# A change to a kernel

A Trainium2 kernel in raw Bass for eight cores. Each change is traced through the code before it is run; then its result is given, and at the end why.

## The inputs

From the reference program:

~~~python
D_MODEL = 1024
BATCH = 8
SEQ = 4096
DEPTH = 1
CHUNK = 64
EPS = 1e-6
POOL_WIDTH = D_MODEL
POOL_WINDOWS = (2, 4, 8, 16)
POOL_GROUPS = len(POOL_WINDOWS)
POOL_GROUP_DIM = POOL_WIDTH // POOL_GROUPS
GLA_HEADS = 4
GLA_KEY_DIM = D_MODEL // 2
GLA_VAL_DIM = D_MODEL
GLA_HEAD_K = GLA_KEY_DIM // GLA_HEADS
GLA_HEAD_V = GLA_VAL_DIM // GLA_HEADS
GLA_GATE_RANK = 16
GLA_GATE_NORMALIZER = 16.0
SPLITS = (
    POOL_WIDTH,
    POOL_WIDTH,
    GLA_KEY_DIM,
    GLA_KEY_DIM,
    GLA_VAL_DIM,
    GLA_VAL_DIM,
    GLA_GATE_RANK,
    D_MODEL,
    D_MODEL,
)
IN_WIDTH = sum(SPLITS)
SPLIT_POINTS = tuple(int(v) for v in np.cumsum(SPLITS)[:-1])
def setup_inputs(seed: int = 0) -> dict:
    key = jax.random.key(seed)
    ks = jax.random.split(key, 16)
    D = D_MODEL
    f32 = jnp.float32
    nrm = lambda k, shape, s: (jax.random.normal(k, shape, f32) * s)
    return {
        "x": nrm(ks[0], (BATCH, SEQ, D), 1.0),
        "c": nrm(ks[1], (BATCH, D), 1.0),
        "g_norm": 1.0 + nrm(ks[2], (DEPTH, D), 0.02),
        "w_ada": nrm(ks[3], (DEPTH, D, 3 * D), 0.5 * D ** -0.5),
        "b_ada": nrm(ks[4], (DEPTH, 3 * D), 0.02),
        "w_in": nrm(ks[5], (DEPTH, D, IN_WIDTH), D ** -0.5),
        "w_pool_group": nrm(ks[6], (DEPTH, POOL_GROUPS, POOL_GROUP_DIM, POOL_GROUP_DIM), POOL_GROUP_DIM ** -0.5),
        "pool_scale": 1.0 + nrm(ks[7], (DEPTH, POOL_WIDTH), 0.1),
        "w_alpha_up": nrm(ks[8], (DEPTH, GLA_GATE_RANK, GLA_KEY_DIM), GLA_GATE_RANK ** -0.5),
        "b_alpha": nrm(ks[9], (DEPTH, GLA_KEY_DIM), 0.1),
        "g_gla_head": 1.0 + nrm(ks[10], (DEPTH, GLA_HEAD_V), 0.02),
        "w_pool_out": nrm(ks[11], (DEPTH, POOL_WIDTH, D), POOL_WIDTH ** -0.5),
        "w_gla_out": nrm(ks[12], (DEPTH, GLA_VAL_DIM, D), GLA_VAL_DIM ** -0.5),
        "w_out": nrm(ks[13], (DEPTH, D, D), D ** -0.5),
        "g_final": 1.0 + nrm(ks[14], (D,), 0.02),
    }
~~~

## The kernel

This version passes the check below. Parts that the changes do not touch are left out, as marked.

~~~python
import math
from contextlib import ExitStack
import numpy as np
import concourse.bass as bass
import concourse.mybir as mybir
from concourse.bass_utils import run_bass_kernel_spmd
F32 = mybir.dt.float32
BF16 = mybir.dt.bfloat16
ALU = mybir.AluOpType
AF = mybir.ActivationFunctionType
_DTSIZE = {F32: 4, BF16: 2}
D = 1024
T = 512
NSUB = T // 128
# ... lines 15 to 22 stand in the diff
         "mgp0": ("w_in", 5136), "mgp1": ("w_in", 5648), "mgg0": ("w_in", 6160), "mgg1": ("w_in", 6672),
         "wpo0": ("w_pool_out", 0), "wpo1": ("w_pool_out", 512), "wgo0": ("w_gla_out", 0), "wgo1": ("w_gla_out", 512),
         "wo0": ("w_out", 0), "wo1": ("w_out", 512)}
AL_COL = 5120
# ... lines 27 to 46 stand in the diff
         "q": ("q", 0, 0), "k": ("k", 0, 0), "wo0": ("wo", 0, 0), "wo1": ("wo", 0, 0)}
FIRST.update({b + h: (b, 0, 4 * int(h)) for b in ("gg", "mgp", "wpo", "mgg", "wgo") for h in "01"})
BLAST = {"v0": ("v", 3), "v1": ("v", 3), "gg0": ("gg", 3), "gg1": ("gg", 7), "q": ("q", 3), "k": ("k", 3),
         "pv0": ("pv", 1), "pg0": ("pg", 1), "pv1": ("pv", 5), "pg1": ("pg", 5),
# ... lines 51 to 60 stand in the diff
class Arena:
    def __init__(self, t):
        self.t = t
        self.off = 0
    def alloc(self, nbytes):
        off = (self.off + 63) // 64 * 64
        self.off = off + nbytes
        return off
    def view(self, off, shape, dtype):
        nfree = 1
        for s in shape[1:]:
            nfree *= s
        nbytes = nfree * _DTSIZE[dtype]
        assert off % 4 == 0 and nbytes % 4 == 0
        ap = self.t[0:shape[0], off // 4:(off + nbytes) // 4]
        if dtype != F32:
            ap = ap.bitcast(dtype)
        if len(shape) == 3:
            ap = ap.rearrange("p (a b) -> p a b", b=shape[2])
        elif len(shape) == 4:
            ap = ap.rearrange("p (a b c) -> p a b c", b=shape[2], c=shape[3])
        return ap
    def new(self, shape, dtype):
        nfree = 1
        for s in shape[1:]:
            nfree *= s
        return self.view(self.alloc(nfree * _DTSIZE[dtype]), shape, dtype)
class Once:
    def __init__(self, e):
        self.e = e
        self.passed = {}
    def wait_ge(self, sem, val):
        if val <= 0 or self.passed.get(sem.name, 0) >= val:
            return
# ... lines 95 to 163 stand in the diff
        out.append(("wgo", 1, j))
        if j == 4:
            out.append(("XG", 2, 1))
    out += [("wo", 0, 0), ("wo", 0, 1), ("al", 2, 0), ("wo", 0, 2), ("up", 2, 0), ("wo", 0, 3), ("us", 2, 0)]
# ... lines 168 to 172 left out
def tile_steps(ti, NT):
# ... lines 174 to 201 left out
    fill = [("gg", j) for j in range(8)] + [("mgp", j) for j in range(4)] + [("wpo", j) for j in range(4)]
    fill += [("mgp", j) for j in range(4, 8)] + [("wpo", j) for j in range(4, 8)] + [("mgg", j) for j in range(8)]
    for f, (name, j) in enumerate(fill):
# ... lines 205 to 228 left out
        if f in (8, 12, 17, 19):
            out.append(("xr", ti, (8, 12, 17, 19).index(f)))
        if nxt and f == 29:
            out.append(("XG", ti + 1, 1))
    out += [("wgo", ti, j) for j in range(8)]
# ... lines 234 to 251 stand in the diff
    blocks = stream(NT)
    for m, (name, ti) in enumerate(blocks):
        if m < 6:
            step = ENTER[TURN[m]][0]
        else:
            kind, i = BLAST[blocks[m - 6][0]]
# ... lines 258 to 266 left out
def psum_turns(order):
    bank, before, number = {}, {}, {}
# ... lines 269 to 271 left out
    def take(kind, ti, i):
        nonlocal p
        nb = KIND[kind]
        count[kind] = count.get(kind, 0) + 1
# ... lines 276 to 283 stand in the diff
            b0 = p
            p = (p + nb) % 6
        bank[(kind, ti, i)] = b0
        before[(kind, ti, i)] = [held[b] for b in range(b0, b0 + nb) if held[b] is not None]
        for b in range(b0, b0 + nb):
            held[b] = (kind, ti, i)
    for step, ti, i in order:
# ... lines 291 to 295 left out
        elif step == "S2":
            take("O", ti, i)
            take("dS", ti, i)
        elif step == "XP":
# ... lines 300 to 305 stand in the diff
        elif step in KIND:
            take(step, ti, i)
    return bank, before, number
def build_nc(NT):
    nc = bass.Bass("TRN2", target_bir_lowering=False)
    NTOK = NT * T
    dr = {}
    def din(name, shape):
        dr[name] = nc.dram_tensor(name, list(shape), F32, kind="ExternalInput").ap()
# ... lines 315 to 320 stand in the diff
    din("w_alpha_up", [128, 512])
    din("g_final", [D])
    y_out = nc.dram_tensor("y", [NTOK, D], F32, kind="ExternalOutput").ap()
# ... lines 324 to 326 left out
    bank, before, number = psum_turns(order)
    blocks = stream(NT)
    place = {b: m for m, b in enumerate(blocks)}
    landed, copied = {}, {}
    count = {}
    for name, home, _, _, _ in PAIR:
        count["d_in_" + home] = count.get("d_in_" + home, 0) + 16
        landed[name] = ("d_in_" + home, count["d_in_" + home])
    for st in order:
        for name in USE:
            if FIRST[name] == st:
                key = "d_keep_" + HOME[name]
                count[key] = count.get(key, 0) + 16
                copied[name] = (key, count[key])
    with ExitStack() as es:
        SB = es.enter_context(nc.sbuf_tensor("arena", [128, 53200], F32))
        PS = es.enter_context(nc.psum_tensor("ps", [128, 8 * 512], F32))
        A = Arena(SB)
        trimask = A.new([128, 128], BF16)
        ident = A.new([128, 128], BF16)
        identf = A.new([128, 128], F32)
        onesf = A.new([128, 128], F32)
        cmask = A.new([128, 512], BF16)
# ... lines 350 to 356 stand in the diff
        gfin_bc = A.new([128, D], F32)
        w_up = A.new([128, 512], BF16)
        wal = A.new([128, 8, 32], BF16)
# ... lines 360 to 370 left out
        hT = [A.new([128, 8, T], BF16) for _ in range(2)]
        alT = A.new([128, T], BF16)
        scs = [A.new([128, 4, 128], BF16) for _ in range(2)]
        offQ, offV, offY, offM, offYP = (A.alloc(n * 1024) for n in (12, 8, 8, 8, 8))
        offP = A.alloc(24 * 1024)
        offY1, offV1, offM1 = offP, offP + 8192, offP + 16384
        offYP1 = A.alloc(8 * 1024)
        offQ1 = A.alloc(12 * 1024)
# ... lines 379 to 388 left out
        offYo = A.alloc(16 * 1024)
# ... lines 390 to 395 left out
        geb, genb = gl, gcum
        hn = [A.view(offG + 2048 * i, [128, D], BF16) for i in range(4)]
        xch = [A.view(offG + 2048 * i, [128, T], F32) for i in range(4)]
# ... lines 399 to 421 stand in the diff
        def ps1(kind, ti, i, n=1):
            b = bank[(kind, ti, i)]
            return PS[:, b * 512:(b + n) * 512]
        def ps_bf(kind, ti, i, n=1):
            return ps1(kind, ti, i, n).bitcast(BF16)
# ... lines 427 to 434 left out
            if n < 8:
                return x_in[n], S["d_xs%d" % n], 16
            return xt[n % 2], S["d_x%d" % (n % 2)], 16 * ((n - 8) // 2 + 1)
# ... lines 438 to 446 stand in the diff
            w = Once(eng)
# ... lines 448 to 454 stand in the diff
                        w.wait_ge(S["e_" + k2], done(k2, t2, i2))
            def block_in(name, ti):
                sl, there = place_of(name, ti)
                if there:
                    w.wait_ge(S[there[0]], there[1])
                if ti < 2 and name in ("pv0", "pv1"):
                    w.wait_ge(S["e_FM"], 16 - 8 * int(name[2]))
                if ti < 2 and name in ("wgo0", "wgo1"):
                    w.wait_ge(S["w_sg"], 2 * int(name[3]) + 2)
                if ti < 2 and name in ("wo0", "wo1"):
                    w.wait_ge(S["w_so"], int(name[2]) + 1)
                return sl
            def columns(kind, ti, j, blk, rhs):
                sl = block_in(blk, ti)
                bank_free(kind, ti, j)
                pb = ps1(kind, ti, j)
                c0 = (j % 4) * 128
# ... lines 472 to 474 left out
            def rows(kind, ti, s, blk, lhs, ready=None):
                sl = [block_in(blk + "0", ti), block_in(blk + "1", ti)]
# ... lines 477 to 484 left out
                r.then_inc(S["m_" + kind], 1)
            for step, ti, i in order:
                n = ti * NSUB + i
                o = own(ti)
                hTt = hT[ti % 2]
                if step == "setup":
# ... lines 491 to 503 stand in the diff
                        bank_free("XPd", ti, 0)
                        bank_free("XPa", ti, 0)
                    for k in range(8):
                        pT = ps_bf("XPd" if k < 4 else "XPa", ti, 0, 2).rearrange("p (k t) -> p k t", t=T)
                        r = eng.transpose(out=pT[:, k % 4, i * 128:(i + 1) * 128], in_=hn[i][:, k * 128:(k + 1) * 128], identity=ident)
                    r.then_inc(S["m_XP"], 1)
                elif step == "al":
# ... lines 511 to 514 left out
                    for k in range(8):
                        c0 = 32 * (k % 4)
# ... lines 517 to 546 left out
                elif step == "kTp":
                    w.wait_ge(S["e_k"], done("k", ti, 3))
                    bank_free("kTp", ti, i)
                    pT = ps_bf("kTp", ti, i).rearrange("p (s h t) -> p s h t", h=4, t=128)
                    for s in range(2):
                        for h in range(4):
                            c0 = (2 * i + s) * 128
# ... lines 554 to 583 left out
                elif step == "oTp":
                    w.wait_ge(S["e_O"], n + 1)
                    bank_free("oTp", ti, i)
                    pT = ps_bf("oTp", ti, i).rearrange("p (k t) -> p k t", t=128)
# ... lines 588 to 606 left out
        def scalar(eng):
            w = Once(eng)
            junk_by = (S["x_sq"], 0)
            for step, ti, i in order:
                n = ti * NSUB + i
                o = own(ti)
                hTt = hT[ti % 2]
                if step == "setup":
                    w.wait_ge(S["d_cols"], 16)
                    eng.activation(out=sc_bf, in_=cols[:, 0:8], func=AF.Silu).then_inc(S["k_sc"], 1)
                elif step == "XA":
                    src, there, val = x_of(n)
                    w.wait_ge(there, val)
                    w.wait_ge(S["x_mean"], n - 1)
# ... lines 621 to 637 stand in the diff
                    eng.copy(out=alT, in_=ps1("al", ti, 0)).then_inc(S["e_al"], 1)
                elif step == "up":
                    w.wait_ge(S["k_nb"], 1)
# ... lines 641 to 643 left out
                    for h in range(4):
                        w.wait_ge(S["m_up"], done("up", ti, h))
                        eng.activation(out=gl[:, h, :], in_=ps1("up", ti, h), func=AF.Exp, scale=-1.0, bias=nb_alpha[:, h:h + 1]).then_inc(S["e_up"], 1)
                    w.wait_ge(S["e_up"], done("up", ti, 3))
                    eng.activation(out=gl, in_=gl, func=AF.Ln, scale=1.0, bias=1.0).then_inc(S["g_ln"], 1)
                elif step == "ux":
                    w.wait_ge(S["g_scan"], 4 * (ti + 1))
                    eng.activation(out=geb, in_=gcum, func=AF.Exp, scale=-1.0 / 16, bias=LNQ).then_inc(S["g_geb"], 1)
                    eng.activation(out=decay[ti % 2], in_=gcum[:, :, 127::128], func=AF.Exp, scale=-1.0 / 16).then_inc(S["g_dec"], 1)
                    w.wait_ge(S["g_dec"], ti + 1)
# ... lines 654 to 692 left out
                elif step == "pv":
                    g, cc = divmod(i, 2)
# ... lines 695 to 714 left out
        def vector(eng):
            w = Once(eng)
            adds = {"n": 0}
            for step, ti, i in order:
                n = ti * NSUB + i
                o = own(ti)
                hTt = hT[ti % 2]
                if step == "setup":
# ... lines 723 to 735 left out
                    eng.tensor_scalar(out=nb_alpha, in0=cols[:, 40:44], scalar1=-1.0, scalar2=None, op0=ALU.mult).then_inc(S["k_nb"], 1)
                    w.wait_ge(S["k_const"], 1)
                elif step == "XA" and ti < 2:
# ... lines 739 to 763 stand in the diff
                    eng.transpose(out=rst, in_=rsx[:, ti % 2, :]).then_inc(S["x_turn"], 1)
                elif step == "XG":
                    w.wait_ge(S["d_rb"], 16 * (ti - 1))
                    for k in range(4 * i, 4 * i + 4):
                        w.wait_ge(S["d_xc%d" % (k % 4)], 16 * (2 * (ti - 2) + k // 4 + 1))
                        eng.tensor_tensor(out=xch[k % 4], in0=xch[k % 4], in1=rs_b, op=ALU.mult).then_inc(S["x_mul"], 1)
                elif step == "us":
                    w.wait_ge(S["g_ln"], ti + 1)
                    w.wait_ge(S["k_tri"], 1)
                    for h in range(4):
                        eng.tensor_tensor_scan(out=gcum[:, h, :], data0=cmask, data1=gl[:, h, :], initial=0.0, op0=ALU.mult, op1=ALU.add).then_inc(S["g_scan"], 1)
                elif step == "FM":
                    sl = place_of("pv%d" % (1 - i // 2), 0)[0]
                    for kk in range(4):
                        w.wait_ge(S["m_FM"], 4 * i + kk + 1)
                        eng.tensor_copy(out=sl[:, 4 * (i % 2) + kk, :], in_=ps1("FM", 0, 4 * i + kk)).then_inc(S["e_FM"], 1)
# ... lines 780 to 788 left out
                elif step == "wso":
                    sl, there = place_of("wo%d" % i, 0)
# ... lines 791 to 873 left out
                    eng.tensor_tensor(out=mrg[o][:, i, :], in0=ps1("wpo", ti, i), in1=mrg[o][:, i, :], op=ALU.mult).then_inc(S["e_wpo"], 1)
                elif step == "wsg":
                    sl, there = place_of("wgo%d" % i, 0)
                    w.wait_ge(S[there[0]], there[1])
                    sl = sl.rearrange("p (k two) n -> p k two n", two=2)
# ... lines 879 to 887 left out
                    eng.tensor_tensor(out=tmpG[i % 2], in0=ps1("wgo", ti, i), in1=ypool[o][:, i, :], op=ALU.mult).then_inc(S["w_tmp"], 1)
# ... lines 889 to 894 left out
                    eng.tensor_tensor(out=yy, in0=ps1("wo", ti, i, 2), in1=yy, op=ALU.add).then_inc(S["e_wo"], 1)
# ... lines 896 to 900 left out
        def gpsimd(eng):
            w = Once(eng)
            for step, ti, i in order:
# ... lines 904 to 912 left out
                elif step == "load" and ti == 0:
                    name, key, _, used, kept = PAIR[i]
                    if used:
                        w.wait_ge(S["m_" + used[0]], done(*used))
# ... lines 917 to 923 stand in the diff
                        eng.tensor_copy(out=trimask, in_=ttf).then_inc(S["k_tri"], 1)
                        w.wait_ge(S["k_const"], 1)
                    if name == "pg0":
                        eng.dma_start(out=wal.rearrange("p k n -> p (k n)"), in_=dr["w_al"]).then_inc(S["d_wal"], 16)
                        eng.dma_start(out=w_up, in_=dr["w_alpha_up"]).then_inc(S["d_wup"], 16)
                        eng.dma_start(out=wpg.rearrange("p g k d -> p (g k d)"), in_=dr["w_pool_group"]).then_inc(S["d_wpg"], 16)
                elif step == "XA":
                    w.wait_ge(S["x_sq"], n + 1)
                    if ti < 2:
                        w.wait_ge(S["x_hn"], n - 1)
                        rs = stat[:, 2 + n % 2:3 + n % 2]
                    else:
                        w.wait_ge(S["k_const"], 1)
                        w.wait_ge(S["x_turn"], ti - 3)
                        rs = rsx[:, ti % 2, i:i + 1]
                    eng.tensor_scalar(out=rs, in0=stat[:, n % 2:n % 2 + 1], scalar1=1.0 / D, scalar2=EPS, op0=ALU.mult, op1=ALU.add).then_inc(S["x_mean"], 1)
                    w.wait_ge(S["x_mean"], n + 1)
                    eng.tensor_tensor(out=rs, in0=rs, in1=mhalf[:, 0:1], op=ALU.pow).then_inc(S["x_rs"], 1)
# ... lines 942 to 974 left out
        def sync(eng):
            w = Once(eng)
            def keep_block(name):
                sl, there = place_of(name, 0)
# ... lines 979 to 986 left out
                eng.dma_start(out=scr[USE.index(name)], in_=sl.rearrange("p k n -> p (k n)")).then_inc(S[copied[name][0]], 16)
            for step, ti, i in order:
                n = ti * NSUB + i
                if step == "setup":
                    eng.dma_start(out=cols[:, 0:54], in_=dr["cols"]).then_inc(S["d_cols"], 16)
                elif step == "XL":
                    r0 = ti * T + i * 128
                    if n >= 10:
# ... lines 995 to 1003 stand in the diff
                    w.wait_ge(S["x_turn"], ti - 1)
                    w.wait_ge(S["d_rb"], 16 * (ti - 3))
                    rows_ = rscr[ti % 2].rearrange("(s q) -> s q", q=128)
                    for b in range(4):
                        eng.dma_start(out=rows_[:, 32 * b:32 * b + 32], in_=rst[32 * b:32 * b + 4, :]).then_inc(S["d_rw"], 16)
                elif step == "XB":
                    w.wait_ge(S["d_rw"], 64 * (ti - 1))
                    w.wait_ge(S["x_mul"], 8 * (ti - 2))
                    eng.dma_start(out=rs_b, in_=rscr[ti % 2:ti % 2 + 1, :].to_broadcast([128, T])).then_inc(S["d_rb"], 16)
                elif step == "XT":
                    if i < 4:
                        w.wait_ge(S["e_q"], done("q", ti - 1, 3))
# ... lines 1016 to 1022 stand in the diff
                    w.wait_ge(S["d_xr%d" % i], 16 * ti)
                    if ti == 0:
                        w.wait_ge(S["m_v"], done("v", 1, 3))
                        w.wait_ge(S[copied["v%d" % (i // 2)][0]], copied["v%d" % (i // 2)][1])
                    elif ti == 1:
                        if i < 2:
                            w.wait_ge(S["m_wgo"], done("wgo", 0, 7))
                        else:
                            w.wait_ge(S["m_dS"], done("dS", 0, 3))
                    else:
                        w.wait_ge(S["d_y%d" % i], 16 * (ti - 1))
                    eng.dma_start(out=(yo1 if ti == 1 else yo)[i], in_=dr["x"][r0:r0 + 128, :]).then_inc(S["d_xr%d" % i], 16)
                elif step == "ys":
                    r0 = ti * T + i * 128
                    w.wait_ge(S["f_out"], n + 1)
                    src, key = (yo1[i], "d_yp%d" % i) if ti == 1 else (yo[i], "d_y%d" % i)
                    eng.dma_start(out=y_out[r0:r0 + 128, :], in_=src).then_inc(S[key], 16)
                elif step == "load" and ti == 1:
                    name, t2 = blocks[i]
# ... lines 1042 to 1046 left out
                    else:
                        before_, t3 = blocks[i - 6]
                        kind, j = BLAST[before_]
                        w.wait_ge(S["m_" + kind], done(kind, t3, j))
                    w.wait_ge(S[copied[name][0]], copied[name][1])
                    sl, there = place_of(name, t2)
# ... lines 1053 to 1059 left out
        with nc.Block() as block:
            @block.tensor
            def _(eng):
                tensor(eng)
            @block.scalar
            def _(eng):
                scalar(eng)
            @block.vector
            def _(eng):
                vector(eng)
            @block.gpsimd
            def _(eng):
                gpsimd(eng)
            @block.sync
            def _(eng):
# ... lines 1075 to 1078 left out
    if NT not in _NC_CACHE:
        _NC_CACHE[NT] = build_nc(NT)
    return _NC_CACHE[NT]
def make_in_maps(inputs, NT, cores):
    f = lambda a: np.ascontiguousarray(np.asarray(a, dtype=np.float32))
    w = {nm: np.asarray(inputs[nm][0], dtype=np.float32) for nm in ("w_ada", "w_in", "w_pool_out", "w_gla_out", "w_out")}
    blk = []
    for name, (src, c0) in BLOCK.items():
        b = w[src][:, c0:c0 + 512]
        if name in ("pvT0", "pvT1"):
            blk.append(b.T.reshape(4, 128, D).transpose(1, 0, 2).reshape(128, 4096))
# ... lines 1090 to 1099 stand in the diff
    for b in cores:
        m = dict(shared)
        m["x"] = f(inputs["x"][b, :NT * T])
        m["xT"] = f(m["x"].reshape(NT, T, 8, 128).transpose(0, 3, 2, 1).reshape(NT, 128, 8 * T))
# ... lines 1104 to 1108 left out
def kernel(**inputs):
    NT = 4096 // T
# ... lines 1111 to 1115 left out
~~~

## The check

Each version is built for the chip and then run in the instruction-level simulator with its race detector on. The run must end, and the outputs must be finite and agree with the reference within bounds. A version can fail by a data race, a semaphore race, a deadlock, NaN or inf, wrong values, a read of memory that it has not written, or a refusal by the build. The simulator fills memory that was never written with NaN and refuses most reads of bytes that still belong to an earlier tile.

## Change 1, to the kernel above

~~~diff
--- before.py
+++ after.py
@@ -15,8 +15,7 @@
 NSLOT = 6
 EPS = 1e-6
 LNQ = math.log(128.0 ** -0.5)
-BLOCK = {"scl0": ("w_ada", 1024), "scl1": ("w_ada", 1536), "shf0": ("w_ada", 0), "shf1": ("w_ada", 512),
-         "gat0": ("w_ada", 2048), "gat1": ("w_ada", 2560),
+BLOCK = {"gat0": ("w_ada", 2048), "gat1": ("w_ada", 2560),
          "pvT0": ("w_in", 0), "pg0": ("w_in", 1024), "pvT1": ("w_in", 512), "pg1": ("w_in", 1536),
          "q": ("w_in", 2048), "k": ("w_in", 2560), "v0": ("w_in", 3072), "v1": ("w_in", 3584),
          "gg0": ("w_in", 4096), "gg1": ("w_in", 4608),
@@ -27,20 +26,18 @@
 NAMES = list(BLOCK)
 USE = ["pg1", "pv1", "pg0", "pv0", "q", "k", "v0", "v1", "gg0", "gg1", "mgp0", "wpo0", "mgp1", "wpo1",
        "mgg0", "mgg1", "wgo0", "wgo1", "wo0", "wo1"]
-PAIR = [("scl0", "s0", ("setup", 0, 0), None, None), ("scl1", "s1", ("setup", 0, 0), None, None),
-        ("shf0", "s2", ("setup", 0, 0), None, None), ("shf1", "s3", ("setup", 0, 0), None, None),
-        ("pg1", "s0", ("ada", 0, 0), ("ada", 0, 0), None), ("pg0", "s1", ("ada", 0, 1), ("ada", 0, 1), None),
-        ("pvT1", "vt0", ("ada", 0, 1), None, None), ("pvT0", "q0", ("ada", 0, 1), None, None),
-        ("v0", "yoA", ("ada", 0, 1), None, None), ("v1", "yoB", ("ada", 0, 1), None, None),
-        ("gat0", "y0", ("ada", 0, 1), None, None), ("gat1", "m0", ("ada", 0, 1), None, None),
-        ("q", "s0", ("pg", 1, 5), ("pg", 1, 5), "pg1"), ("k", "s1", ("pg", 1, 1), ("pg", 1, 1), "pg0"),
-        ("gg0", "s2", ("pv", 1, 5), ("pv", 1, 5), "pv1"), ("gg1", "s3", ("pv", 1, 1), ("pv", 1, 1), "pv0"),
-        ("mgp0", "s0", ("q", 1, 3), ("q", 1, 3), "q"), ("wpo0", "s1", ("k", 1, 3), ("k", 1, 3), "k"),
+PAIR = [("pg1", "s0", ("setup", 0, 0), None, None), ("pg0", "s1", ("ada", 0, 5), ("ada", 0, 5), None),
+        ("pvT1", "vt0", ("ada", 0, 5), None, None), ("pvT0", "q0", ("ada", 0, 5), None, None),
+        ("v0", "yoA", ("ada", 0, 5), None, None), ("v1", "yoB", ("ada", 0, 5), None, None),
+        ("gg0", "s0", ("pg", 1, 5), ("pg", 1, 5), "pg1"), ("gg1", "s1", ("pg", 1, 1), ("pg", 1, 1), "pg0"),
+        ("gat0", "q1", ("FM", 0, 3), ("FM", 0, 15), None), ("gat1", "m0", ("FM", 0, 3), ("FM", 0, 15), None),
+        ("q", "s2", ("pv", 1, 5), ("pv", 1, 5), "pv1"), ("k", "s3", ("pv", 1, 1), ("pv", 1, 1), "pv0"),
+        ("mgp0", "s0", ("gg", 1, 3), ("gg", 1, 3), "gg0"), ("wpo0", "s2", ("q", 1, 3), ("q", 1, 3), "q"),
+        ("mgp1", "s3", ("k", 1, 3), ("k", 1, 3), "k"), ("wpo1", "s1", ("gg", 1, 7), ("gg", 1, 7), "gg1"),
         ("wo0", "vt0", ("S2", 0, 3), ("dS", 0, 3), None),
-        ("mgp1", "s2", ("gg", 1, 3), ("gg", 1, 3), "gg0"), ("wpo1", "s3", ("gg", 1, 7), ("gg", 1, 7), "gg1"),
-        ("mgg0", "s0", ("mgp", 1, 3), ("mgp", 1, 3), "mgp0"), ("mgg1", "s1", ("wpo", 1, 3), ("wpo", 1, 3), "wpo0"),
-        ("wgo0", "s2", ("mgp", 1, 7), ("mgp", 1, 7), "mgp1"), ("wo1", "vt1", ("S2", 1, 3), ("dS", 1, 3), None),
-        ("wgo1", "s3", ("wpo", 1, 7), ("wpo", 1, 7), "wpo1")]
+        ("mgg0", "s0", ("mgp", 1, 3), ("mgp", 1, 3), "mgp0"), ("mgg1", "s2", ("wpo", 1, 3), ("wpo", 1, 3), "wpo0"),
+        ("wgo0", "s3", ("mgp", 1, 7), ("mgp", 1, 7), "mgp1"), ("wgo1", "s1", ("wpo", 1, 7), ("wpo", 1, 7), "wpo1"),
+        ("wo1", "vt1", ("S2", 1, 3), ("dS", 1, 3), None)]
 HOME = {name: home for name, home, _, _, _ in PAIR}
 HOME.update({"pv1": "s2", "pv0": "s3"})
 FIRST = {"pv1": ("pv", 0, 6), "pv0": ("pv", 0, 2), "pg1": ("pg", 0, 6), "pg0": ("pg", 0, 2), "v0": ("v", 0, 0), "v1": ("v", 0, 0),
@@ -51,10 +48,11 @@
          "mgp0": ("mgp", 3), "wpo0": ("wpo", 3), "mgp1": ("mgp", 7), "wpo1": ("wpo", 7),
          "mgg0": ("mgg", 3), "wgo0": ("wgo", 3), "mgg1": ("mgg", 7), "wgo1": ("wgo", 7),
          "wo0": ("wo", 3), "wo1": ("wo", 3)}
-TURN = (5, 0, 1, 4, 2, 3)
+TURN = (5, 0, 2, 4, 3, 1)
 ENTER = {5: (("S2", 1, 3), ("m", "dS", 1, 3), None), 0: (("mgg", 1, 3), ("m", "mgg", 1, 3), "mgg0"),
-         1: (("mgg", 1, 7), ("m", "mgg", 1, 7), "mgg1"), 4: (("wgo", 1, 7), ("e", "wgo", 1, 7), None),
-         2: (("wgo", 1, 3), ("m", "wgo", 1, 3), "wgo0"), 3: (("wgo", 1, 7), ("m", "wgo", 1, 7), "wgo1")}
+         2: (("mgg", 1, 7), ("m", "mgg", 1, 7), "mgg1"), 4: (("wgo", 1, 7), ("e", "wgo", 1, 7), None),
+         3: (("wgo", 1, 3), ("m", "wgo", 1, 3), "wgo0"), 1: (("wgo", 1, 7), ("m", "wgo", 1, 7), "wgo1")}
+EARLY = [(0, 6), (0, 7), (0, 4), (0, 5), (1, 6), (1, 7)]
 POOL = [6, 7, 4, 5, 2, 3, 0, 1]
 KIND = {"ada": 0, "al": 1, "up": 1, "v": 2, "gg": 1, "q": 1, "k": 1, "sc": 1, "O": 2, "dS": 2, "pv": 1, "pg": 1,
         "mgp": 1, "wpo": 1, "mgg": 1, "wgo": 1, "wo": 2, "XPd": 2, "XPa": 2, "kTp": 1, "oTp": 1, "FM": 1, "gb": 2}
@@ -95,69 +93,65 @@
         self.passed[sem.name] = val
         self.e.wait_ge(sem, val)
 def pair_steps():
-    out = []
-    for m, j in enumerate(POOL):
-        out.append(("pg", 0, j))
-        if 3 <= m < 7:
-            out.append(("XA", 1, m - 3))
-    out += [("al", 0, 0)] + [("XP", 1, s) for s in range(NSUB)] + [("XF", 1, 0), ("FM", 0, 0), ("up", 0, 0)]
-    out += [("pg", 1, 6), ("FM", 0, 1), ("pg", 1, 7), ("FM", 0, 2), ("pg", 1, 4), ("FM", 0, 3), ("us", 0, 0), ("pg", 1, 5)]
-    out += [("pv", 0, 6), ("ux", 0, 0), ("pv", 0, 7), ("pg", 1, 2), ("pg", 1, 3), ("pv", 0, 4), ("pv", 0, 5), ("pg", 1, 0), ("pg", 1, 1)]
-    out += [("pv", 0, j) for j in POOL[4:]]
-    for s in range(NSUB):
-        out += [("v", 0, s), ("pv", 1, POOL[2 * s]), ("pv", 1, POOL[2 * s + 1])]
-    out += [("ada", 0, 4), ("ada", 0, 5), ("gcol", 0, 0)]
-    out += [("q", 0, h) for h in range(4)] + [("k", 0, h) for h in range(4)]
-    out += [("v", 1, 0), ("al", 1, 0), ("kTp", 0, 0), ("kTp", 0, 1), ("v", 1, 1), ("up", 1, 0), ("v", 1, 2), ("us", 1, 0), ("v", 1, 3), ("ux", 1, 0)]
-    out += [("q", 1, h) for h in range(4)] + [("k", 1, 0), ("k", 1, 1), ("S1", 0, 0), ("k", 1, 2), ("k", 1, 3)]
-    fill = [("gg", ti, j) for ti in range(2) for j in range(8)]
+    out = [("pg",) + e for e in EARLY] + [("pg", 1, 4), ("pg", 1, 5), ("pg", 0, 2), ("pg", 0, 3), ("pg", 0, 0), ("pg", 0, 1), ("al", 0, 0)]
+    out += [("pg", 1, 2), ("pg", 1, 3), ("up", 0, 0), ("pg", 1, 0), ("pg", 1, 1), ("us", 0, 0), ("FM", 0, 0), ("ux", 0, 0)]
+    out += [("FM", 0, n) for n in range(1, 4)]
+    more = [[], [("v", 0, 0)], [("v", 0, 1)], [("v", 0, 2)], [("v", 0, 3)], [("gg", 0, 0), ("gg", 0, 1)], [("gg", 0, 2), ("gg", 0, 3)],
+            [("gg", 0, j) for j in range(4, 8)]]
+    for n in range(8):
+        out += [("pv", n // 4, POOL[2 * (n % 4)]), ("pv", n // 4, POOL[2 * (n % 4) + 1])] + more[n]
+    out += [("q", 0, h) for h in range(4)] + [("v", 1, 0), ("v", 1, 1)] + [("k", 0, h) for h in range(4)]
+    out += [("v", 1, 2), ("kTp", 0, 0), ("kTp", 0, 1), ("al", 1, 0), ("ada", 0, 8), ("ada", 0, 9), ("gcol", 0, 0), ("up", 1, 0), ("v", 1, 3), ("us", 1, 0)]
+    out += [("S1", 0, 0), ("gg", 1, 0), ("ux", 1, 0)] + [("gg", 1, j) for j in range(1, 4)]
+    out += [("q", 1, h) for h in range(4)] + [("k", 1, h) for h in range(4)]
+    fill = [("gg", 1, j) for j in range(4, 8)]
     for half in range(2):
         for ti in range(2):
             fill += [("mgp", ti, 4 * half + j) for j in range(4)] + [("wpo", ti, 4 * half + j) for j in range(4)]
     fill += [("mgg", ti, j) for ti in range(2) for j in range(8)]
     for f, st in enumerate(fill):
-        if f % 7 == 0 and f < 56:
-            n = f // 7
+        if f % 6 == 0 and f < 48:
+            n = f // 6
             out.append(("S2", n // 4, n % 4))
             if n < 7:
                 out.append(("S1", (n + 1) // 4, (n + 1) % 4))
         out.append(st)
         if f == 1:
             out += [("kTp", 1, 0), ("kTp", 1, 1)]
-        if f % 7 == 2 and f < 56:
-            out.append(("on", f // 28, f // 7 % 4))
-        if f == 8:
-            out += [("oTp", 0, 0), ("yg", 0, 0)]
-        if f % 7 == 5 and 7 < f < 56:
-            out += [("oTp", f // 28, f // 7 % 4), ("yg", f // 28, f // 7 % 4)]
-        if f == 24:
+        if f % 6 == 2 and f < 48:
+            out.append(("on", f // 24, f // 6 % 4))
+        if f % 6 == 5 and f < 48:
+            out += [("oTp", f // 24, f // 6 % 4), ("yg", f // 24, f // 6 % 4)]
+        if f == 16:
             out.append(("gdg", 0, 0))
-        if f == 27:
+        if f == 20:
             out.append(("gb", 0, 0))
-        if f == 53:
-            out.append(("wso", 0, 0))
-        if f in (30, 34, 38, 42):
-            out.append(("xr", 0, (f - 30) // 4))
-        if f in (38, 40):
-            out.append(("XL", 2, (f - 38) // 2))
-        if f in (44, 47, 51, 54):
-            s = (44, 47, 51, 54).index(f)
+        if f in (28, 31, 34, 40):
+            out.append(("xr", 0, (28, 31, 34, 40).index(f)))
+        if f in (27, 29):
+            out.append(("XL", 2, (f - 27) // 2))
+        if f in (33, 35, 39, 41):
+            s = (33, 35, 39, 41).index(f)
             out.append(("XA", 2, s))
             if s < 2:
                 out.append(("XL", 2, s + 2))
-        if f == 55:
+        if f == 38:
+            out += [("XT", 2, k) for k in range(4)]
+        if f == 43:
             out.append(("XW", 2, 0))
+        if f == 45:
+            out.append(("wso", 0, 0))
+        if f == 47:
+            out.append(("XB", 2, 0))
+        if f == 48:
+            out.append(("wsg", 0, 0))
         if f == 50:
-            out += [("XT", 2, k) for k in range(4)]
-        if f == 60:
-            out.append(("wsg", 0, 0))
-        if f == 62:
-            out += [("wso", 0, 1), ("wsg", 0, 1)]
+            out.append(("wsg", 0, 1))
     for j in range(8):
         out.append(("wgo", 0, j))
-        if j == 0:
-            out.append(("XB", 2, 0))
-        if j == 6:
+        if j == 1:
+            out.append(("wso", 0, 1))
+        if j == 5:
             out += [("XG", 2, 0)] + [("XT", 2, k) for k in range(4, 8)]
     out += [("xr", 1, s) for s in range(NSUB)]
     for j in range(8):
@@ -234,18 +228,23 @@
     if nxt:
         out += [("al", ti + 1, 0), ("wo", ti, 0), ("up", ti + 1, 0), ("wo", ti, 1), ("wo", ti, 2), ("us", ti + 1, 0), ("wo", ti, 3), ("ux", ti + 1, 0)]
     else:
-        out += [("wo", ti, s) for s in range(NSUB)]
+        out += [("wo", ti, 0), ("wo", ti, 1), ("fin", ti, 0), ("ys", ti, 0), ("wo", ti, 2), ("fin", ti, 1), ("ys", ti, 1), ("wo", ti, 3)]
     return out
 def steps(NT):
     out = [("setup", 0, 0)] + [("XL", ti, s) for ti in range(2) for s in range(NSUB)]
-    for s in range(NSUB):
-        out += [("XA", 0, s), ("XP", 0, s)]
-    out += [("ada", 0, j) for j in range(4)] + [("mod", 0, 0), ("XF", 0, 0)]
+    for ti in range(2):
+        for s in range(NSUB):
+            out += [("XA", ti, s), ("XP", ti, s)]
+        out.append(("XR", ti, 0))
+    out += [("AL", 0, j) for j in range(8)] + [("AC", 0, 0), ("ada", 0, 0)]
+    for j in range(8):
+        if j < 7:
+            out += [("AC", 0, j + 1), ("ada", 0, j + 1)]
+        out += [("mod", 0, j), ("XF", 0, j), ("pgk", 0, j)]
     out += pair_steps()
     for ti in range(2, NT):
         out += tile_steps(ti, NT)
-    for s in range(NSUB):
-        out += [("fin", NT - 1, s), ("ys", NT - 1, s)]
+    out += [("fin", NT - 1, 2), ("ys", NT - 1, 2), ("fin", NT - 1, 3), ("ys", NT - 1, 3)]
     behind = {}
     for n, (_, _, step, _, _) in enumerate(PAIR):
         behind.setdefault(step, []).append(("load", 0, n))
@@ -276,8 +275,10 @@
         number[(kind, ti, i)] = count[kind]
         if kind == "O":
             b0 = 6
+        elif kind == "wo" and i % 2:
+            b0 = 6
         elif kind == "ada":
-            b0, nb = 7, 1
+            b0, nb = (6 + i % 2 if i < 8 else 7), 1
         else:
             if p + nb > 6:
                 p = 0
@@ -300,6 +301,12 @@
             if i == 0:
                 take("XPd", ti, 0)
                 take("XPa", ti, 0)
+        elif step == "pgk":
+            if i == 0:
+                for t2, j in EARLY:
+                    take("pg", t2, j)
+        elif step == "pg" and (ti, i) in EARLY:
+            pass
         elif step == "FM":
             for k in range(4):
                 take("FM", 0, 4 * i + k)
@@ -315,6 +322,7 @@
     din("x", [NTOK, D])
     din("xT", [NT, 128, 8 * T])
     din("cols", [128, 54])
+    din("w_mod", [8, 128, 2048])
     din("w_blk", [len(NAMES), 128, 4096])
     din("w_al", [128, 256])
     din("w_pool_group", [128, 2048])
@@ -350,7 +358,7 @@
         mhalf = A.new([128, 16], F32)
         cols = A.new([128, 56], F32)
         g1_col = A.new([128, 8], F32)
-        shift_col = A.new([128, 8], F32)
+        mod = A.new([128, 16], F32)
         gate_col = A.new([128, 8], F32)
         nb_alpha = A.new([128, 4], F32)
         sc_bf = A.new([128, 8], BF16)
@@ -399,23 +407,26 @@
         gate_bc = A.view(offQ, [128, D], F32)
         tmpG = [A.view(offG + 8192 + 2048 * i, [128, T], F32) for i in range(2)]
         on = [A.view(offG + 12288 + 2048 * i, [128, D], BF16) for i in range(2)]
-        slots = [A.new([128, 8, 512], BF16) for _ in range(4)]
+        offSlot = A.alloc(32 * 1024)
+        slots = [A.view(offSlot + 8192 * i, [128, 8, 512], BF16) for i in range(4)]
         slots += [A.view(o, [128, 8, 512], BF16) for o in (offYP1, offQ1)]
         home = {"s%d" % i: slots[i] for i in range(4)}
         home.update({key: A.view(o, [128, 8, 512], BF16) for key, o in
-                     (("vt0", offV), ("vt1", offV1), ("q0", offQ), ("yoA", offYo), ("yoB", offYo + 8192), ("y0", offY), ("m0", offM))})
+                     (("vt0", offV), ("vt1", offV1), ("q0", offQ), ("q1", offQ1), ("yoA", offYo), ("yoB", offYo + 8192), ("m0", offM))})
         assert A.off <= 53200 * 4, A.off
         tz, ttf = (A.view(offG + 13312 + 512 * i, [128, 128], F32) for i in range(2))
         diag = A.view(offG + 8192, [128, 8, 128], F32)
+        adaf = [A.view(o, [128, 8, 256], F32) for o in (offSlot + 16384, offSlot + 24576, offYP, offM)]
+        adab = [A.view(o, [128, 8, 256], BF16) for o in (offY, offY + 4096, offYP1, offYP1 + 4096)]
         wT = [A.view(o, [128, 4, D], BF16) for o in (offQ, offV)]
         wpg = A.view(offQ1 + 4096, [128, 4, 2, 256], BF16)
         names = ["m_" + k for k in KIND] + ["e_" + k for k in KIND]
         names += ["d_cols", "d_wup", "d_wal", "d_wpg", "d_gfin", "d_x0", "d_x1"] + ["d_xs%d" % n for n in range(8)]
-        names += ["d_xc%d" % k for k in range(4)] + ["d_rw", "d_rb"]
+        names += ["d_ad%d" % k for k in range(4)] + ["d_xc%d" % k for k in range(4)] + ["d_rw", "d_rb"]
         names += ["d_xr%d" % s for s in range(4)] + ["d_y%d" % s for s in range(4)] + ["d_yp%d" % s for s in range(4)]
-        names += ["d_in_" + key for key in home] + ["d_keep_" + key for key in home if key not in ("q0", "y0", "m0")] + ["d_w%d" % i for i in range(NSLOT)]
+        names += ["d_in_" + key for key in home] + ["d_keep_" + key for key in home if key not in ("q0", "q1", "m0")] + ["d_w%d" % i for i in range(NSLOT)]
         names += ["k_zero", "k_ident", "k_tri", "k_fill", "k_const", "k_sc", "k_nb", "k_g1", "k_mod", "k_diag"]
-        names += ["m_XP", "x_sq", "x_mean", "x_rs", "x_hn", "x_hT", "x_hTa", "x_mul", "x_turn", "g_ln", "g_scan", "g_geb", "g_dec", "g_done", "s_bf",
+        names += ["m_XP", "x_raw", "x_rawa", "k_cast", "k_casta", "x_sq", "x_mean", "x_rs", "x_hn", "x_hT", "x_hTa", "x_mul", "x_turn", "g_ln", "g_scan", "g_geb", "g_dec", "g_done", "s_bf",
                   "o_sq", "o_mean", "o_rs", "o_yg", "p_old", "p_hist", "p_add", "p_comb", "p_fix", "p_out", "w_tmp", "w_sg", "w_so",
                   "f_sq", "f_mean", "f_rs", "f_out"]
         S = {n: es.enter_context(nc.semaphore(n)) for n in names}
@@ -438,9 +449,8 @@
         def own(ti):
             return 1 if ti == 1 else 0
         def tile_in(w, ti):
-            if ti < 2:
-                w.wait_ge(S["x_hT"], 4 * (ti + 1))
-                w.wait_ge(S["x_hTa"], 4 * (ti + 1))
+            if ti == 0:
+                w.wait_ge(S["x_hT"], 8)
             else:
                 w.wait_ge(S["x_hTa"], 8 * ti)
         def tensor(eng):
@@ -448,7 +458,7 @@
             def bank_free(kind, ti, i):
                 for k2, t2, i2 in before[(kind, ti, i)]:
                     if k2 in ("XPd", "XPa"):
-                        w.wait_ge(S["x_hT" if k2 == "XPd" else "x_hTa"], 4 * (t2 + 1))
+                        w.wait_ge(S["x_raw" if k2 == "XPd" else "x_rawa"], t2 + 1)
                     elif k2 == "oTp":
                         w.wait_ge(S["o_yg"], done(k2, t2, i2))
                     else:
@@ -491,13 +501,31 @@
                     w.wait_ge(S["k_tri"], 1)
                 elif step == "ada":
                     w.wait_ge(S["k_sc"], 1)
-                    sl = block_in(("scl0", "scl1", "shf0", "shf1", "gat0", "gat1")[i], 0)
+                    w.wait_ge(S["k_g1"], min(i - 1, 7) + i // 8)
                     pa = ps1("ada", 0, i)
-                    for cc in range(4):
+                    if i < 8:
+                        w.wait_ge(S["k_cast"], i + 1)
+                        w.wait_ge(S["k_casta"], i + 1)
+                        sl, n0, c0 = adab[i % 4], 2, 2 * i
+                    else:
+                        sl, n0, c0 = block_in("gat%d" % (i - 8), 0), 4, 4 * (i - 4)
+                    for cc in range(n0):
                         for k in range(8):
-                            r = eng.matmul(pa[:, 4 * i + cc:4 * i + cc + 1], lhsT=sl[:, k, cc * 128:(cc + 1) * 128], rhs=sc_bf[:, k:k + 1],
+                            r = eng.matmul(pa[:, c0 + cc:c0 + cc + 1], lhsT=sl[:, k, cc * 128:(cc + 1) * 128], rhs=sc_bf[:, k:k + 1],
                                            start=(k == 0), stop=(k == 7))
                     r.then_inc(S["m_ada"], 1)
+                elif step == "pgk":
+                    sl = block_in("pg1", 0)
+                    w.wait_ge(S["x_hT"], i + 1)
+                    w.wait_ge(S["x_hTa"], i + 1)
+                    for t2, j in EARLY:
+                        if i == 0:
+                            bank_free("pg", t2, j)
+                        r = eng.matmul(ps1("pg", t2, j), lhsT=sl[:, i, (j % 4) * 128:(j % 4 + 1) * 128], rhs=hT[t2][:, i, :], start=(i == 0), stop=(i == 7))
+                        if i == 7:
+                            r.then_inc(S["m_pg"], 1)
+                elif step == "pg" and (ti, i) in EARLY:
+                    pass
                 elif step == "XP":
                     w.wait_ge(S["x_hn"], n + 1)
                     if i == 0:
@@ -621,17 +649,23 @@
                     w.wait_ge(*junk_by)
                     junk_by = (S["x_sq"], n + 1)
                     eng.activation(out=junk, in_=src, func=AF.Square, accum_out=stat[:, n % 2:n % 2 + 1]).then_inc(S["x_sq"], 1)
+                elif step == "XR":
+                    w.wait_ge(S["m_XP"], 4 * (ti + 1))
+                    eng.copy(out=hTt[:, 4:8, :].rearrange("p k t -> p (k t)"), in_=ps_bf("XPa", ti, 0, 2)).then_inc(S["x_rawa"], 1)
+                elif step == "AC":
+                    w.wait_ge(S["d_ad%d" % (i % 4)], 16 * (i // 4 + 1))
+                    w.wait_ge(S["m_ada"], i - 3)
+                    eng.copy(out=adab[i % 4][:, :, 128:256], in_=adaf[i % 4][:, :, 128:256]).then_inc(S["k_casta"], 1)
                 elif step == "XF":
-                    w.wait_ge(S["m_XP"], 4 * (ti + 1))
-                    w.wait_ge(S["k_mod"], 2)
-                    pT = ps_bf("XPa", ti, 0, 2).rearrange("p (k t) -> p k t", t=T)
-                    for k in range(4, 8):
-                        r = eng.activation(out=hTt[:, k, :], in_=pT[:, k - 4, :], func=AF.Identity, scale=g1_col[:, k:k + 1], bias=shift_col[:, k:k + 1])
-                        r.then_inc(S["x_hTa"], 1)
+                    w.wait_ge(S["k_mod"], i + 1)
+                    w.wait_ge(S["x_raw"], 2)
+                    w.wait_ge(S["x_rawa"], 2)
+                    eng.activation(out=hT[1][:, i, :], in_=hT[1][:, i, :], func=AF.Identity, scale=g1_col[:, i:i + 1],
+                                   bias=mod[:, 2 * i + 1:2 * i + 2]).then_inc(S["x_hTa"], 1)
                 elif step == "XG":
                     for k in range(4 * i, 4 * i + 4):
                         w.wait_ge(S["x_mul"], 8 * (ti - 2) + k + 1)
-                        r = eng.activation(out=hTt[:, k, :], in_=xch[k % 4], func=AF.Identity, scale=g1_col[:, k:k + 1], bias=shift_col[:, k:k + 1])
+                        r = eng.activation(out=hTt[:, k, :], in_=xch[k % 4], func=AF.Identity, scale=g1_col[:, k:k + 1], bias=mod[:, 2 * k + 1:2 * k + 2])
                         r.then_inc(S["x_hTa"], 1)
                 elif step == "al":
                     w.wait_ge(S["m_al"], ti + 1)
@@ -739,25 +773,30 @@
                     w.wait_ge(S["x_rs"], n + 1)
                     w.wait_ge(S["m_XP"], 4 * ti)
                     eng.tensor_scalar(out=hn[i], in0=x_of(n)[0], scalar1=stat[:, 2 + n % 2:3 + n % 2], scalar2=None, op0=ALU.mult).then_inc(S["x_hn"], 1)
+                elif step == "XR":
+                    w.wait_ge(S["m_XP"], 4 * (ti + 1))
+                    eng.tensor_copy(out=hTt[:, 0:4, :].rearrange("p k t -> p (k t)"), in_=ps_bf("XPd", ti, 0, 2)).then_inc(S["x_raw"], 1)
+                elif step == "AC":
+                    w.wait_ge(S["d_ad%d" % (i % 4)], 16 * (i // 4 + 1))
+                    w.wait_ge(S["m_ada"], i - 3)
+                    eng.tensor_copy(out=adab[i % 4][:, :, 0:128], in_=adaf[i % 4][:, :, 0:128]).then_inc(S["k_cast"], 1)
                 elif step == "mod":
-                    w.wait_ge(S["m_ada"], 4)
-                    pa = ps1("ada", 0, 0)
-                    eng.tensor_tensor(out=g1_col, in0=pa[:, 0:8], in1=cols[:, 16:24], op=ALU.add).then_inc(S["k_g1"], 1)
-                    eng.tensor_tensor(out=shift_col, in0=pa[:, 8:16], in1=cols[:, 24:32], op=ALU.add).then_inc(S["k_mod"], 1)
-                    w.wait_ge(S["k_g1"], 1)
-                    eng.scalar_tensor_tensor(out=g1_col, in0=g1_col, scalar=1.0, in1=cols[:, 8:16], op0=ALU.add, op1=ALU.mult).then_inc(S["k_mod"], 1)
-                    w.wait_ge(S["k_mod"], 2)
+                    w.wait_ge(S["m_ada"], i + 1)
+                    bias = cols[:, 16:32].rearrange("p (two j) -> p j two", two=2)
+                    eng.tensor_tensor(out=mod[:, 2 * i:2 * i + 2], in0=ps1("ada", 0, i)[:, 2 * i:2 * i + 2], in1=bias[:, i, :], op=ALU.add).then_inc(S["k_g1"], 1)
+                    w.wait_ge(S["k_g1"], i + 1)
+                    eng.scalar_tensor_tensor(out=g1_col[:, i:i + 1], in0=mod[:, 2 * i:2 * i + 1], scalar=1.0, in1=cols[:, 8 + i:9 + i],
+                                             op0=ALU.add, op1=ALU.mult).then_inc(S["k_mod"], 1)
+                elif step == "XF":
+                    w.wait_ge(S["k_mod"], i + 1)
+                    w.wait_ge(S["x_raw"], 2)
+                    w.wait_ge(S["x_rawa"], 1)
+                    eng.tensor_scalar(out=hT[0][:, i, :], in0=hT[0][:, i, :], scalar1=g1_col[:, i:i + 1], scalar2=mod[:, 2 * i + 1:2 * i + 2],
+                                      op0=ALU.mult, op1=ALU.add).then_inc(S["x_hT"], 1)
                 elif step == "gcol":
-                    w.wait_ge(S["m_ada"], 6)
-                    eng.tensor_tensor(out=gate_col, in0=ps1("ada", 0, 0)[:, 16:24], in1=cols[:, 46:54], op=ALU.add).then_inc(S["e_ada"], 6)
-                    w.wait_ge(S["e_ada"], 6)
-                elif step == "XF":
-                    w.wait_ge(S["m_XP"], 4 * (ti + 1))
-                    pT = ps_bf("XPd", ti, 0, 2).rearrange("p (k t) -> p k t", t=T)
-                    for k in range(4):
-                        r = eng.tensor_scalar(out=hTt[:, k, :], in0=pT[:, k, :], scalar1=g1_col[:, k:k + 1], scalar2=shift_col[:, k:k + 1],
-                                              op0=ALU.mult, op1=ALU.add)
-                        r.then_inc(S["x_hT"], 1)
+                    w.wait_ge(S["m_ada"], 10)
+                    eng.tensor_tensor(out=gate_col, in0=ps1("ada", 0, 8)[:, 16:24], in1=cols[:, 46:54], op=ALU.add).then_inc(S["e_ada"], 10)
+                    w.wait_ge(S["e_ada"], 10)
                 elif step == "XW":
                     w.wait_ge(S["x_rs"], 4 * (ti + 1))
                     w.wait_ge(S["d_rw"], 64 * (ti - 2))
@@ -917,7 +956,7 @@
                     if kept:
                         w.wait_ge(S[copied[kept][0]], copied[kept][1])
                     eng.dma_start(out=home[key].rearrange("p k n -> p (k n)"), in_=dr["w_blk"][NAMES.index(name)]).then_inc(S[landed[name][0]], 16)
-                    if name == "shf1":
+                    if name == "pg1":
                         w.wait_ge(S["k_fill"], 3)
                         w.wait_ge(S["k_ident"], 1)
                         eng.tensor_copy(out=ident, in_=identf)
@@ -995,9 +1034,6 @@
                         w.wait_ge(S["x_sq"], n - 1)
                     elif n >= 8:
                         w.wait_ge(S["x_hn"], n - 1)
-                    elif ti == 1:
-                        for name in ("scl0", "scl1", "shf0", "shf1"):
-                            w.wait_ge(S[landed[name][0]], landed[name][1])
                     dst, there, _ = x_of(n)
                     eng.dma_start(out=dst, in_=dr["x"][r0:r0 + 128, :]).then_inc(there, 16)
                 elif step == "XW":
@@ -1016,7 +1052,11 @@
                     else:
                         w.wait_ge(S["x_hTa"], 8 * (ti - 1) + i - 3)
                     eng.dma_start(out=xch[i % 4], in_=dr["xT"][ti, :, i * T:(i + 1) * T]).then_inc(S["d_xc%d" % (i % 4)], 16)
-                elif step == "XF" and ti == 1:
+                elif step == "AL":
+                    w.wait_ge(S["k_cast"], i - 3)
+                    w.wait_ge(S["k_casta"], i - 3)
+                    eng.dma_start(out=adaf[i % 4].rearrange("p k n -> p (k n)"), in_=dr["w_mod"][i]).then_inc(S["d_ad%d" % (i % 4)], 16)
+                elif step == "FM" and i == 0:
                     eng.dma_start(out=gfin_bc, in_=dr["g_final"].rearrange("(o n) -> o n", o=1).to_broadcast([128, D])).then_inc(S["d_gfin"], 16)
                 elif step == "xr":
                     r0 = ti * T + i * 128
@@ -1090,10 +1130,11 @@
         else:
             blk.append(b.reshape(8, 128, 512).transpose(1, 0, 2).reshape(128, 4096))
     as_cols = lambda a: np.asarray(a, dtype=np.float32).reshape(-1, 128).T
+    ada = w["w_ada"][:, :2 * D].reshape(8, 128, 2, 8, 128)
     pad16 = lambda a, axis: np.concatenate([a, np.zeros_like(a)], axis=axis)
     b_ada = inputs["b_ada"][0]
     shared = dict(
-        w_blk=f(np.stack(blk)), w_al=f(pad16(w["w_in"][:, AL_COL:AL_COL + 16].reshape(8, 128, 16).transpose(1, 0, 2), 2).reshape(128, 256)),
+        w_blk=f(np.stack(blk)), w_mod=f(ada[:, :, ::-1].transpose(3, 1, 0, 2, 4).reshape(8, 128, 2048)), w_al=f(pad16(w["w_in"][:, AL_COL:AL_COL + 16].reshape(8, 128, 16).transpose(1, 0, 2), 2).reshape(128, 256)),
         w_pool_group=f(np.asarray(inputs["w_pool_group"][0]).reshape(4, 2, 128, 256).transpose(2, 0, 1, 3).reshape(128, 2048)),
         w_alpha_up=f(np.tile(pad16(np.asarray(inputs["w_alpha_up"][0], dtype=np.float32), 0), (4, 1))), g_final=f(inputs["g_final"]))
     maps = []
~~~

### Trace

1. The hunks, in order.
- BLOCK loses the four scale/shift blocks. PAIR moves homes: pg1 and pg0 in s0/s1, gat0 in q1, gg0/gg1 in s0/s1, q/k in s2/s3.
- TURN and ENTER follow the new last owners. EARLY lists six `pg` steps.
- `pair_steps`, the tail of `tile_steps` and `steps` are reordered; XR, AL, AC, pgk and per-column mod/XF are added.
- `psum_turns`: ada 0..7 in banks 6/7, ada 8..9 in 7, odd `wo` in 6-7, EARLY taken at pgk 0.
- Memory: `w_mod`, `mod`, `offSlot`, `adaf`, `adab`. Semaphores: `d_ad*`, `x_raw`, `x_rawa`, `k_cast`, `k_casta`.
- Engine bodies: raw transposes are copied to hT, then scaled in place, tile 0 on Vector and tile 1 on Scalar.

2. Are the host layout and the columns right? `reshape(8, 128, 2, 8, 128)` gives (k, p, half, j, n). `[:, :, ::-1]` puts scale before shift. The transpose gives (j, p, k, half, n), so a row is k*256 + half*128 + n, which is `adaf` as [128, 8, 256]. For i=3, cc=0 writes column 6 (scale) and cc=1 column 7 (shift). `bias[:, 3, :]` is cols 19 and 27, the old pair `16:24` and `24:32`. `mod[:, 6:7]` feeds g1 and `mod[:, 7:8]` is the shift, also in XG. Values agree.

3. Staging ring. AL 0..3 need no wait; AL 4 waits `k_cast`/`k_casta` >= 1, AL 7 waits >= 4, so each refill of `adaf[i % 4]` follows both casts of i-4. AC 4 waits `d_ad0` >= 32 and `m_ada` >= 1; AC 7 waits `m_ada` >= 4. The second DMA on `d_ad0` is issued only after both engines passed 16, so completions of two DMAs cannot mix. AL runs on sync F32 to F32, so no cast is asked of HWDGE.

4. The ada banks. The wait is `min(i - 1, 7) + i // 8`: i=0 and 1 none, i=2 waits 1, i=7 waits 6, i=8 and 9 wait 8. Bank 6 is rewritten by ada 2 only after mod 0 read it. ada 8 and 9 fill columns 16..23 of bank 7, and `gcol` reads `ps1("ada", 0, 8)[:, 16:24]` after `m_ada` >= 10. Each column's k-group finishes before the next starts; the Trainium skill's PSUM page says `first_mm` clears bits, not data, so earlier columns survive. O's first turn waits `e_ada` at 7 and 10; gcol adds 10.

5. Transposes and EARLY. The allocator gives XPd0 banks 0-1, XPa0 2-3, XPd1 4-5, XPa1 0-1. XPa1 waits `x_raw` >= 1, which Vector raises at XR 0, before its XA 1 work. EARLY then takes 2,3,4,5,0,1, with waits `x_rawa` 1, `x_raw` 2 and `x_rawa` 2. Six groups stay open, but each has its own bank, so no start clears another. All six j are 4..7, hence block pg1. At i=7 `m_pg` rises in EARLY order, matching the counts 1..6; `pg (1,4)` gets bank 2 again and waits on `e_pg` of (0,6), whose consumer step precedes it.

6. In-place scaling. Vector XF waits `k_mod` i+1, `x_raw` 2, `x_rawa` 1; Scalar XF waits `x_raw` 2, `x_rawa` 2. That orders both halves of each hT, same-engine read-after-write included. `tile_in(0)` waits `x_hT` 8, tile 1 `x_hTa` 8, tile 2 `x_hTa` 16, since XG adds 8. XT's `8 * (ti - 1) + i - 3` keeps its base of 8.

7. Does this chain hang? PE: ada 0, ada 1, pgk 0, ada 2. Vector: AC 0, AC 1, mod 0, XF 0, AC 2. pgk 0 needs XF 0, which needs ada 0 only. AC 4 needs ada 0. Sync blocks at AL 4 until cast 0, whose x loads were issued earlier on sync. The wait removed from XL held back the second tile's x loads behind the scale/shift blocks, which no longer exist. No cycle.

8. Aliases of the staging views. `adaf[0:2]` are s2/s3, next written by FM copies; FM matmuls follow ada 7 on PE, which waited both casts at 8. `offM` receives gat1 after `m_FM` 16. `wpg` spans offQ1+4096..8192, inside gat0's 8192 bytes; gat0 waits `("FM", 0, 15)`, number 16, after the last wpg read. The q of tile 1 is evacuated after PE passed ada 8. `adab` in offY and offYP1 is read last by ada 7, before `m_pg` can release a gate consumer. Do the early AL loads hit x_in or a setup buffer? The placement of `x_in`, `xt` and junk is left out, so it stays unsettled. Casts at least follow XR 1, whose `m_XP` 8 covers all hn reads.

9. Slot handovers. s0: pg1, gg0, mgp0, mgg0; pg (1,5) is the last j>=4 user, gg (1,3) the last of gg0. s1: pg0, gg1, wpo1, wgo1. s2: pv1, q, wpo0, mgg1. s3: pv0, k, mgp1, wgo0. ENTER names mgg0, mgg1, wgo1, wgo0 for 0, 2, 1, 3, which agrees. Copies wait through `copied[kept]`, and FIRST precedes each release. The shorter `d_keep` list drops q0, q1, m0, whose blocks are not in USE.

10. Reordered fill. gb at f=20 follows S2 (0,3) at f=18, so gate_bc over offQ is written after the q reads on PE. wgo0 loads after f=31 and wgo1 after f=35, before wsg at 48 and 50; wo1 after f=42, before wso 1. xr 0 waits for `v (1,3)` and the copies. Earlier XT still waits `e_q`. v (1,0) follows every pv step, but the evacuation waits into offP are left out.

11. Odd `wo` uses 6-7, with O and earlier `wo` in `before`, so S2 of the next tile waits `e_wo`. The last tile's fin steps stay in increasing n, matching `f_out` n+1. `mod` takes 64 bytes where `shift_col` had a 64-aligned 32, and the slots keep 32 KiB; the arena does not grow.

12. Weighing: no printed line yields a fault. The riskiest new access is gat0 over `wpg` in offQ1, closed by `("FM", 0, 15)`; next are the early AL writes to offYP and offM, resting on unseen placements. The forecast is that the version should pass.

Verdict before the run: it passes the check (chance of passing: 80 in 100).

### Result

The version passed the check. It also gave the right result on a Trainium2 chip.

## Why change 1 passed

A near version failed with a data race:

~~~text
PsumBankConflict: PSUM bank conflict (core 0): PE WRITE(ps) and the earlier DVE READ(ps) both use PSUM bank 7, partitions 0-31, and nothing orders them: the earlier instruction is DVE instruction #48 and engine PE is only synchronized with DVE instructions through #47.
Prior Instruction I-9252 : DVE TensorTensor out=[dt.float32@arena_set+736:[[53200, 128], [1, 2]]] in=[dt.float32@ps_set+3584:[[4096, 128], [1, 2]], dt.float32@arena_set+672:[[53200, 128], [8, 2]]] op=AluOpType.add  update:S[k_g1]++1
[cut]
~~~

From that version to this one:

~~~diff
--- before.py
+++ after.py
@@ -279,5 +279,5 @@
             b0 = 6
         elif kind == "ada":
-            b0, nb = 7, 1
+            b0, nb = (6 + i % 2 if i < 8 else 7), 1
         else:
             if p + nb > 6:
@@ -502,4 +502,5 @@
                 elif step == "ada":
                     w.wait_ge(S["k_sc"], 1)
+                    w.wait_ge(S["k_g1"], min(i - 1, 7) + i // 8)
                     pa = ps1("ada", 0, i)
                     if i < 8:
@@ -783,5 +784,5 @@
                     w.wait_ge(S["m_ada"], i + 1)
                     bias = cols[:, 16:32].rearrange("p (two j) -> p j two", two=2)
-                    eng.tensor_tensor(out=mod[:, 2 * i:2 * i + 2], in0=ps1("ada", 0, 0)[:, 2 * i:2 * i + 2], in1=bias[:, i, :], op=ALU.add).then_inc(S["k_g1"], 1)
+                    eng.tensor_tensor(out=mod[:, 2 * i:2 * i + 2], in0=ps1("ada", 0, i)[:, 2 * i:2 * i + 2], in1=bias[:, i, :], op=ALU.add).then_inc(S["k_g1"], 1)
                     w.wait_ge(S["k_g1"], i + 1)
                     eng.scalar_tensor_tensor(out=g1_col[:, i:i + 1], in0=mod[:, 2 * i:2 * i + 1], scalar=1.0, in1=cols[:, 8 + i:9 + i],
@@ -795,5 +796,5 @@
                 elif step == "gcol":
                     w.wait_ge(S["m_ada"], 10)
-                    eng.tensor_tensor(out=gate_col, in0=ps1("ada", 0, 0)[:, 16:24], in1=cols[:, 46:54], op=ALU.add).then_inc(S["e_ada"], 10)
+                    eng.tensor_tensor(out=gate_col, in0=ps1("ada", 0, 8)[:, 16:24], in1=cols[:, 46:54], op=ALU.add).then_inc(S["e_ada"], 10)
                     w.wait_ge(S["e_ada"], 10)
                 elif step == "XW":
~~~

The easiest place to break is the PSUM bank shared by an `ada` matmul and the `mod` that follows the previous one. PE issues ada 0, ada 1, pgk 0; Vector issues AC 1, mod 0, XF 0. Ada 1 waits for `k_cast` 2, so it is ordered after the cast of AC 1, but nothing orders it against mod 0.

The near version put every `ada` in bank 7. Its message names a DVE add that reads `ps_set+3584`. Since 3584 = 7*512, and the read takes 2 columns from column 0 and raises `k_g1`, this is mod 0. The PE write is not named; it is likely ada 1, and DVE #47 is likely the cast of AC 1.

Here `b0, nb = (6 + i % 2 if i < 8 else 7), 1` gives mod 0 bank 6 while ada 1 writes bank 7, and `ps1("ada", 0, i)` follows the bank. Ada 2, the next writer of bank 6, waits `k_g1` 1. Ada 7 waits 6, and ada 8 and 9 wait 8.

The message reports the conflict by bank and partitions, and the Trainium skill's PSUM page states the deciding rule: two engines may not use one bank and quadrant at once, even at different columns. That page reports a hardware error for such a pair on trn2. The near version on a chip: not run.

The trace in hindsight. The forecast was right. Step 4 decided it, through the `k_g1` waits and the alternating banks. It never says that ada 1 may run beside mod 0, and step 12 ranks gat0 over `wpg` as riskiest instead.

Step 1 is false where it counts "pg1 and pg0 in s0/s1" among the homes that PAIR moves: the old PAIR already had pg1 in s0 and pg0 in s1.

Step 7 is false in "XF 0, which needs ada 0 only": Vector's XF 0 also waits `x_raw` 2 and `x_rawa` 1, Scalar's `x_rawa` 2. Those come from XR, so no cycle follows.

Step 9 is false in "The shorter `d_keep` list": 11 homes less 3 leave 8, both before and after.

Steps 8 and 10 rested on left-out lines (`x_in`, `xt`, junk, the evacuation waits); the result settles that the checker found no conflict there.

To carry over. When one large producer step is split into a pipeline whose consumer on another engine runs beside the next producer, check that the two use different PSUM banks and that each reuse of a bank waits for its last reader; disjoint columns are not enough.
